# Values projection regrouped: 512-column units split over the contraction, one PSUM bank per token tile, with new bank tables and waits

A Trainium2 kernel in raw Bass, reviewed for correctness before it was run.

## The reference

~~~python
import math
import jax, jax.numpy as jnp
from jax import lax
import numpy as np
D_MODEL = 1024
BATCH = 1
SEQ = 1024
DEPTH = 1
DEC_BATCH = 8
DEC_SEQ = 8
PAST_LEN = 8192
PAGE_SIZE = 128
H_A = 4
DK_A = D_MODEL // 16
DV_A = D_MODEL // 8
GATE_RANK = 16
GATE_NORM = 16.0
H_B = 4
DK_B = D_MODEL // 8
DV_B = D_MODEL // 8
D_FF = -(-8 * D_MODEL // (3 * 256)) * 256
CHUNK = 32
EPS = 1e-6
SPLIT_SIZES = (H_A * DK_A, H_A * DK_A, H_A * DV_A, H_A * DV_A, GATE_RANK,
               H_B * DK_B, H_B * DK_B, H_B * DV_B, H_B * DV_B)
D_IN = sum(SPLIT_SIZES)
kernel_name = "hymba_gla_hgrn2_step"
def rmsnorm(x, g):
    xf = x.astype(jnp.float32)
    y = xf * lax.rsqrt(jnp.mean(xf * xf, axis=-1, keepdims=True) + EPS) * g.astype(jnp.float32)
    return y.astype(x.dtype)
def head_rmsnorm(o, g):
    return o * lax.rsqrt(jnp.mean(o * o, axis=-1, keepdims=True) + EPS) * g.astype(jnp.float32)
def chunk_gated_linear(q, k, v, log_a, s0):
    B, T, H, K = q.shape
    n = -(-T // CHUNK)
    pad = n * CHUNK - T
    f32 = jnp.float32
    q, k, v, log_a = (t.astype(f32) for t in (q, k, v, log_a))
    if pad:
        pw = ((0, 0), (0, pad), (0, 0), (0, 0))
        q, k, v, log_a = (jnp.pad(t, pw) for t in (q, k, v, log_a))
    def to_chunks(t):
        return t.reshape(B, n, CHUNK, H, t.shape[-1]).transpose(1, 0, 3, 2, 4)
    qc, kc, vc = to_chunks(q), to_chunks(k), to_chunks(v)
    bc = jnp.cumsum(to_chunks(log_a), axis=3)
    mask = jnp.tril(jnp.ones((CHUNK, CHUNK), dtype=bool))
    def step(S, xs):
        qi, ki, vi, bi = xs
        q_in = qi * jnp.exp(bi)
        k_in = ki * jnp.exp(-bi)
        att = jnp.where(mask, jnp.einsum('bhtk,bhsk->bhts', q_in, k_in), 0.0)
        o = jnp.einsum('bhtk,bhkv->bhtv', q_in, S) + jnp.einsum('bhts,bhsv->bhtv', att, vi)
        b_last = bi[:, :, -1:, :]
        S = jnp.exp(b_last[:, :, 0, :])[..., None] * S + jnp.einsum(
            'bhsk,bhsv->bhkv', ki * jnp.exp(b_last - bi), vi)
        return S, o
    S, o = lax.scan(step, s0.astype(f32), (qc, kc, vc, bc))
    o = o.transpose(1, 0, 3, 2, 4).reshape(B, n * CHUNK, H, -1)[:, :T]
    return o, S
def mixer(h, s_gla, s_hgrn, w_in, w_a2, b_a, lb, onorm_a, onorm_b, w_o):
    B, T, _ = h.shape
    idx, acc = [], 0
    for s in SPLIT_SIZES[:-1]:
        acc += s
        idx.append(acc)
    p = h @ w_in
    qa, ka, va, ga, lra, qb, fb, ib, gb = jnp.split(p.astype(jnp.float32), idx, axis=-1)
    qa = qa.reshape(B, T, H_A, DK_A) * (DK_A ** -0.5)
    ka = ka.reshape(B, T, H_A, DK_A)
    va = va.reshape(B, T, H_A, DV_A)
    log_alpha = jax.nn.log_sigmoid(lra @ w_a2.astype(jnp.float32) + b_a.astype(jnp.float32)) / GATE_NORM
    log_alpha = log_alpha.reshape(B, T, H_A, DK_A)
    oa, sa = chunk_gated_linear(qa, ka, va, log_alpha, s_gla)
    oa = head_rmsnorm(oa, onorm_a) * jax.nn.silu(ga.reshape(B, T, H_A, DV_A))
    qb = jax.nn.silu(qb.reshape(B, T, H_B, DK_B))
    f = lb + (1.0 - lb) * jax.nn.sigmoid(fb.reshape(B, T, H_B, DK_B))
    kb = 1.0 - f
    ib = ib.reshape(B, T, H_B, DV_B)
    ob, sb = chunk_gated_linear(qb, kb, ib, jnp.log(f), s_hgrn)
    ob = head_rmsnorm(ob, onorm_b) * jax.nn.silu(gb.reshape(B, T, H_B, DV_B))
    o = jnp.concatenate([oa.reshape(B, T, H_A * DV_A), ob.reshape(B, T, H_B * DV_B)], axis=-1)
    return o.astype(h.dtype) @ w_o, sa, sb
def swiglu(h, w1, w3, w2):
    return (jax.nn.silu(h @ w1) * (h @ w3)) @ w2
def trunk(x, s_gla, s_hgrn, norm_mix, w_in, w_a2, b_a, lb_all, onorm_a, onorm_b, w_o,
          norm_ffn, w1, w3, w2, norm_final):
    sa_list, sb_list = [], []
    for l in range(DEPTH):
        lb = lb_all[l].reshape(H_B, DK_B)
        m, sa, sb = mixer(rmsnorm(x, norm_mix[l]), s_gla[l], s_hgrn[l], w_in[l], w_a2[l], b_a[l],
                          lb, onorm_a[l], onorm_b[l], w_o[l])
        x = x + m
        x = x + swiglu(rmsnorm(x, norm_ffn[l]), w1[l], w3[l], w2[l])
        sa_list.append(sa)
        sb_list.append(sb)
    return rmsnorm(x, norm_final), jnp.stack(sa_list), jnp.stack(sb_list)
def setup_inputs(seed: int = 0) -> dict:
    key = jax.random.key(seed)
    ks = jax.random.split(key, 20)
    f32 = jnp.float32
    nrm = lambda k, shape, s: jax.random.normal(k, shape, f32) * s
    return {
        "x_prompt": nrm(ks[0], (BATCH, SEQ, D_MODEL), 1.0),
        "x_sample": nrm(ks[1], (DEC_BATCH, DEC_SEQ, D_MODEL), 1.0),
        "state_gla": nrm(ks[2], (DEPTH, DEC_BATCH, H_A, DK_A, DV_A), 2.0),
        "state_hgrn": nrm(ks[3], (DEPTH, DEC_BATCH, H_B, DK_B, DV_B), 0.5),
        "norm_mix": 1.0 + nrm(ks[4], (DEPTH, D_MODEL), 0.02),
        "w_in": nrm(ks[5], (DEPTH, D_MODEL, D_IN), D_MODEL ** -0.5),
        "w_a2": nrm(ks[6], (DEPTH, GATE_RANK, H_A * DK_A), GATE_RANK ** -0.5),
        "b_a": nrm(ks[7], (DEPTH, H_A * DK_A), 0.01),
        "lb_param": nrm(ks[8], (DEPTH + 1, H_B * DK_B), 1.0),
        "onorm_a": 1.0 + nrm(ks[9], (DEPTH, DV_A), 0.02),
        "onorm_b": 1.0 + nrm(ks[10], (DEPTH, DV_B), 0.02),
        "w_o": nrm(ks[11], (DEPTH, D_MODEL, D_MODEL), D_MODEL ** -0.5),
        "norm_ffn": 1.0 + nrm(ks[12], (DEPTH, D_MODEL), 0.02),
        "w1": nrm(ks[13], (DEPTH, D_MODEL, D_FF), D_MODEL ** -0.5),
        "w3": nrm(ks[14], (DEPTH, D_MODEL, D_FF), D_MODEL ** -0.5),
        "w2": nrm(ks[15], (DEPTH, D_FF, D_MODEL), D_FF ** -0.5),
        "norm_final": 1.0 + nrm(ks[16], (D_MODEL,), 0.02),
    }
def reference(x_prompt, x_sample, state_gla, state_hgrn, norm_mix, w_in, w_a2, b_a, lb_param,
              onorm_a, onorm_b, w_o, norm_ffn, w1, w3, w2, norm_final):
    lb_all = jnp.cumsum(jax.nn.softmax(lb_param.astype(jnp.float32), axis=0), axis=0)
    zeros_a = jnp.zeros((DEPTH, BATCH, H_A, DK_A, DV_A), jnp.float32)
    zeros_b = jnp.zeros((DEPTH, BATCH, H_B, DK_B, DV_B), jnp.float32)
    weights = (norm_mix, w_in, w_a2, b_a, lb_all, onorm_a, onorm_b, w_o, norm_ffn, w1, w3, w2, norm_final)
    y_prompt, sa_p, sb_p = trunk(x_prompt, zeros_a, zeros_b, *weights)
    y_sample, sa_s, sb_s = trunk(x_sample, state_gla, state_hgrn, *weights)
    return (y_prompt, y_sample, sa_p, sb_p, sa_s, sb_s)
_drawn_inputs = setup_inputs
def setup_inputs(seed=0):
    import zlib
    import numpy as np
    out = dict(_drawn_inputs(seed))
    spreads = {}
    factors = {'b_a': 8.0, 'onorm_a': 6.138, 'onorm_b': 6.118, 'norm_ffn': 4.385, 'norm_final': 2.863}
    for name, (base, spread) in spreads.items():
        noise = np.random.default_rng([zlib.crc32(name.encode()), seed]).standard_normal(out[name].shape)
        drawn = base * np.exp(spread * noise) if base else spread * noise
        out[name] = __import__('jax').numpy.asarray(drawn.astype(out[name].dtype))
    for name, factor in factors.items():
        out[name] = (out[name] * factor).astype(out[name].dtype)
    return out
~~~

## The kernel before

This version passed the check below.

Parts that the change does not touch are left out, as marked.

~~~python
from contextlib import ExitStack
import concourse.bass as bass
from concourse import mybir
F32 = mybir.dt.float32
F32R = mybir.dt.float32r
U32 = mybir.dt.uint32
ACT = mybir.ActivationFunctionType
ALU = mybir.AluOpType
P = 128
D = 1024
KT_D = D // P
SEQ = 1024
HALF = 512
SB, ST = 8, 8
NS = SB * ST
NTOK = SEQ + NS
HA, KA = 4, 64
HB = 4
NH = HA + HB
V = 128
RANK = 16
RANK2 = 2 * RANK
SLOTS = HA // 2 + HB
DFF = 2816
GROUPS = DFF // 256
CH = 32
SC = 128
NSC = HALF // SC
NCH = SC // CH
EPS = 1e-6
GATE_NORM = 16.0
A_UNITS, V_UNITS, G_UNITS, O_UNITS = 6, 4, 4, 4
L_UNIT = A_UNITS
L_SIZE = KT_D * RANK2
V0_UNIT = L_UNIT + 1
G0_UNIT = V0_UNIT + V_UNITS
O0_UNIT = G0_UNIT + G_UNITS
HALF_UNITS = O0_UNIT + O_UNITS
F0_UNIT = 2 * HALF_UNITS
A_TILES = 2 * (A_UNITS + G_UNITS)
QT, KTL, GT = 0, SLOTS, 2 * SLOTS
FT = KTL + HA // 2
C_ID, C_ONE, C_CAUSAL = 0, 128, 256
C_M32 = 384
C_SMASK = C_M32 + SLOTS * SC
C_BMASK = C_SMASK + NS
C_ALL = C_BMASK + SB
C_M8 = C_ALL
C_STORED = C_M8 + SLOTS * NS
V_GMIX, V_GFFN, V_BA, V_LB, V_ONA, V_ONB, V_ALL = 0, 8, 16, 18, 26, 27, 28
PLACE = [4, 5, 6, 7, 0, 1, 2, 3, 8]
FF_CHUNKS = [(0, 384), (384, 384), (768, 320)]
def half_tiles(h):
    tiles = [(PLACE[4 * h + j], P, j * P) for j in range(4)]
    return tiles + [(8, NS, HALF)] if h == 0 else tiles
OUT_TILES = [0, 1, 2, 3, 4, 5, 8, 6, 7]
FINAL_TILES = [0, 1, 2, 3, 4, 5, 6, 8, 7]
ORDER = [0, 2, 4, 5, 1, 3, 6, 7]
A_PLACES = [(g, at, ORDER[4 * g + at]) for at in (0, 1) for g in (0, 1)]
B_PLACES = [(g, at, ORDER[4 * g + at]) for g in (0, 1) for at in (2, 3)]
S_ORDER = [4, 5, 2, 3, 0, 1]
S_PIECES = [[1, 0, 0, 1, 1], [1, 1, 1, 0, 0]]
S_PLACES = [[0, 2, 1, 3], [4, 5, 6, 7]]
G_COLS = [[(0, 256), (256, 256 + NS)], [(0, HALF)]]
G_PIECES = [[(2, 4, 2, 2), (0, 3, 2, 4), (0, 3, 2, 4), (0, 4, 0, 0)],
            [(1, 1, 1, 2), (0, 1, 1, 2), (0, 1, 1, 2), (0, 3, 0, 0)]]
def g_pieces(h, c, at):
    done = sum(sum(G_PIECES[h][m]) for m in range(c)) + sum(G_PIECES[h][c][:at])
    return range(done, done + G_PIECES[h][c][at])
def g_piece(h, n):
    part = n % 2
    q = n // 2 % len(G_COLS[h])
    g, ft = divmod(n // 2 // len(G_COLS[h]), 2)
    return g, ft, q, part
def g_ended(h, c):
    ends = [(g + 1) * 4 * len(G_COLS[h]) - 1 for g in range(G_UNITS)]
    return [g for at in range(4) for n in g_pieces(h, c, at) for g in range(G_UNITS) if n == ends[g]]
def g_bank(h, g, ft, q):
    return 4 + 2 * ft + q if h == 0 else (6, 4)[g % 2] + ft
def o_bank(h, r):
    return (4, 0)[r % 2] if h == 0 else (4, 6)[r % 2]
def piece(m):
    return S_ORDER[2 * (m // 2):2 * (m // 2) + 2], [(2 * (m % 2), 7), (2 * (m % 2) + 1, 3)]
def head_place(n):
    return (n // 2, KA * (n % 2), KA) if n < HA else (n - HA + HA // 2, 0, P)
def build(nc, x_prompt, x_sample, state_gla, state_hgrn, wstream_a, wstream_l, wstream_b, wstream_f,
          consts, pvec, w_a2, norm_final,
          y_prompt, y_sample, new_gla_p, new_hgrn_p, new_gla_s, new_hgrn_s):
    with ExitStack() as ctx:
        def sem(name):
            return ctx.enter_context(nc.semaphore(name))
        def tensor(scope, name, shape, dt=F32):
            return scope.enter_context(nc.sbuf_tensor(name, shape, dt))
        con = tensor(ctx, "con", [P, C_ALL])
        pv = tensor(ctx, "pv", [P, V_ALL])
        wa2 = tensor(ctx, "wa2", [RANK2, HA * KA])
        x_res = tensor(ctx, "x_res", [P, 9, D])
        raw0 = tensor(ctx, "raw0", [P, 2048])
        whi = [tensor(ctx, f"whi{s}", [P, 2048], F32R) for s in range(2)]
        wlo = [tensor(ctx, f"wlo{s}", [P, 2048], F32R) for s in range(2)]
        small = tensor(ctx, "small", [P, 88])
        ms = small[:, 0:9]
# ... lines 103 to 171 left out
        ps = ctx.enter_context(nc.psum_tensor("ps", [P, 8, 512], F32))
# ... lines 173 to 245 left out
        def _(sp):
# ... lines 247 to 286 left out
            for h in range(2):
                u0 = h * HALF_UNITS
                for r in range(O0_UNIT):
# ... lines 290 to 292 left out
                    if u == 2:
                        sp.dma_start(con[:, C_M32:], consts[:, C_M32:C_ALL]).then_inc(c_ld, 16)
                        sp.dma_start(m8, consts[:, C_M8:]).then_inc(c_ld, 16)
                        for part in range(2):
                            sp.dma_start(wa2[part * RANK:(part + 1) * RANK, :], w_a2).then_inc(c_ld, 16)
                    if r < A_UNITS:
                        load_unit(u, wstream_a[r])
# ... lines 300 to 309 left out
                if h == 0:
                    sp.wait_ge(used, O0_UNIT)
                    sp.wait_ge(ev_v, G0_UNIT + 2)
                    for b in range(SB):
                        sp.dma_start(val_p[32 * (b % 4):32 * (b % 4) + ST, b // 4, :],
                                     val[b * ST:(b + 1) * ST, 4, :]).then_inc(s_vp, 16)
                sp.wait_ge(att_pe, 2 * (u_chunks(h)))
                sp.wait_ge(pool_k, u_chunks(h))
                if h == 0:
# ... lines 319 to 321 left out
                    for j in range(4):
                        t = 4 + j
                        sp.dma_start(val[:, j, :], x_prompt[t * P:(t + 1) * P, :]).then_inc(x_ld[3], 16)
                    load_o(u0, 2)
                    store_sample_states([0, 1])
# ... lines 327 to 352 left out
            for n, t in enumerate(FINAL_TILES):
# ... lines 354 to 358 left out
                else:
                    for q in range(2):
                        sp.wait_ge(yf_done, n + 1 + q)
                        cols = slice(512 * q, 512 * (q + 1))
                        sp.dma_start(y_prompt[t * P:(t + 1) * P, cols], x_res[:, PLACE[t], cols]).then_inc(out_st, 16)
            sp.wait_ge(out_st, 2 * 16 * NH + 16 * 10)
        def act_copies_before(u):
            h, r = divmod(u, HALF_UNITS)
            return G0_UNIT * h + min(r, G0_UNIT)
        def slot_of(u):
            return u % 2 if u < F0_UNIT else (u - F0_UNIT) % 3
        IN_HALVES = [0, V0_UNIT, HALF_UNITS + V0_UNIT]
# ... lines 371 to 373 left out
        def _(pool):
# ... lines 375 to 377 left out
            for h in range(2):
# ... lines 379 to 382 left out
                nc.gpsimd.tensor_copy(hi, lo).then_inc(paired, 1)
                pool.wait_ge(ev_v, HALF_UNITS * h + L_UNIT + 3)
                pool.wait_ge(ev_a, 2 + act_copies_before(HALF_UNITS * h + L_UNIT))
                parts = [p_main[:, :, 0:2, :]] + ([p_samp[:, 0:2, :]] if h == 0 else [])
                for part in parts:
# ... lines 388 to 460 left out
        N_STAGES = 4
# ... lines 462 to 493 left out
        def _(act):
            act.preload_act_table_set("natural_log_exp_and_others")
            def split_hi(u):
# ... lines 497 to 505 left out
                if u in IN_HALVES:
                    first = 1024
                    nc.scalar.activation(whi[s][:, 0:first], raw_of(u)[:, 0:first], ACT.Copy).then_inc(half_done, 1)
                nc.scalar.activation(whi[s][:, first:size], raw_of(u)[:, first:size], ACT.Copy).then_inc(hi_done, 1)
            def inverse_root(stat, to, ln_sem, count, done):
                rows = stat.shape[0]
# ... lines 512 to 514 left out
            def squares(n):
# ... lines 516 to 521 left out
                if n == 3:
                    act.wait_ge(ev_v, F0_UNIT + 2)
                cnt = tiles_before(n)
                for m, (place, rows, x, scratch) in enumerate(main + ([samp] if samp else [])):
# ... lines 526 to 535 left out
            def first_squares(group):
# ... lines 537 to 546 left out
                inverse_root(ms[0:rows, place:place + num], rs[0:rows, place:place + num],
                             lnms_done, group + 1, rs_done)
            def first_hi(p, kk):
                act.wait_ge(tr_done, 4 * p + kk + 1)
                for e in range(2):
                    k = 2 * kk + e
# ... lines 553 to 570 left out
            def fold(scratch):
                nc.scalar.activation(scratch, x_res[NS:P, 8, :], ACT.Copy).then_inc(fold_act, 1)
            def out_hi(C):
                c = C % NSC
                act.wait_ge(og_dve, C + 1)
                nc.scalar.activation(pr_main[:, c, GT:GT + NH, :], p_main[:, c, 0:NH, :],
                                     ACT.Copy).then_inc(oh_act, 1)
            def exps(C):
                c, j = C % NSC, C % 2
# ... lines 580 to 631 left out
            def copy_o(C):
                c = C % NSC
                act.wait_ge(o_pe, 2 * (C + 1))
                for g in range(2):
                    o = ps[:, g, :].rearrange("p (n t) -> p n t", n=4)
                    nc.scalar.activation(p_main[:, c, 4 * g:4 * g + 4, :], o, ACT.Copy).then_inc(o_act, 1)
                    nc.scalar.activation(sum_place(C, g), o, ACT.Square).then_inc(osq_act, 1)
            act.sem_inc(ev_a, 2)
            for h in range(2):
                u0 = HALF_UNITS * h
                bc = (h == 0)
                def evacuate(i, e):
# ... lines 644 to 653 left out
                    else:
                        src = ps[:, b0, :].rearrange("p (c o t) -> p c o t", c=NSC, o=1)
                        last = nc.scalar.activation(p_main[:, :, bass.ds(tile, 1), :], src, ACT.Copy)
                    last.then_inc(ev_a, 1)
                if h == 0:
                    act.wait_ge(eps_set, 1)
                    first_squares(0)
                    split_hi(0)
                    act.wait_ge(pv_ld, 16)
                    for kk in range(4):
                        first_hi(0, kk)
                    first_squares(1)
                    split_hi(1)
                    first_squares(2)
                    for kk in range(4):
                        first_hi(1, kk)
                    turned_hi(0, KT_D)
                    act.wait_ge(lb_v, 1)
                    nc.scalar.activation(lbw[:, 0:2, :], lbw[:, 0:2, :], ACT.Exp).then_inc(lb_e, 1)
                    evacuate(0, 0)
                    split_hi(2)
                    evacuate(0, 1)
                else:
                    act.wait_ge(used, u0)
                    act.wait_ge(ev_v, HALF_UNITS + 2)
                    fold(val[0:NS, 4, :])
                with act.Fori(1 - h, A_UNITS // 2) as i:
                    for e in range(2):
                        u = u0 + e
                        s = slot_of(u + 1)
                        act.wait_ge(raw0_ld, i * 32 + 16 * (u + 1))
                        nc.scalar.activation(whi[s][:], raw0[:], ACT.Copy).then_inc(hi_done, 1)
                        evacuate(i, e)
                u = u0 + L_UNIT
                split_hi(u + 1)
                act.wait_ge(used, u + 1)
                nc.scalar.activation(lr_t[h][:, 0:256], ps[0:RANK2, 4 * (u % 2), 0:256], ACT.Copy).then_inc(ev_a, 1)
                def split_after(v):
                    split_hi(u0 + V0_UNIT + v + 1)
                def values(v):
                    u = u0 + V0_UNIT + v
                    act.wait_ge(used, u + 1)
                    for t in range(2):
                        last = nc.scalar.activation(val[:, t, 256 * v:256 * (v + 1)],
                                                    ps[:, 4 * (u % 2), 256 * t:256 * (t + 1)], ACT.Copy)
                    last.then_inc(ev_a, 1)
                split_after(0)
                act.wait_ge(ev_v, u0 + L_UNIT + 3)
                act.wait_ge(ev_a, 2 + act_copies_before(u0 + V0_UNIT))
                parts = [p_main[:, :, FT:FT + HB, :]] + ([p_samp[:, FT:FT + HB, :]] if bc else [])
                for part in parts:
                    nc.scalar.activation(part, part, ACT.Sigmoid).then_inc(sig_done, 1)
                parts = [p_main[:, :, 2:6, :]] + ([p_samp[:, 2:6, :]] if bc else [])
                for part in parts:
                    nc.scalar.activation(part, part, ACT.Silu)
                values(0)
                split_after(1)
                values(1)
                act.preload_act_table_set("natural_log_exp_and_others")
                split_after(2)
                act.wait_ge(z_dve, h + 1)
                if bc:
                    act.wait_ge(z_s_dve, 1)
                azs = [(az_m, b_main[:, :, 0:2, :])] + ([(az_s, b_samp[:, 0:2, :])] if bc else [])
                base = 0 if h == 0 else 2
                for n, (az, z) in enumerate(azs):
                    nc.scalar.activation(az, z, ACT.Abs).then_inc(az_done, 1)
                    act.wait_ge(az_done, base + n + 1)
                    nc.scalar.activation(az, az, ACT.Exp, scale=-1.0).then_inc(aze_done, 1)
                    act.wait_ge(aze_done, base + n + 1)
                    nc.scalar.activation(az, az, ACT.Ln, bias=ones[:, 0:1]).then_inc(azl_done, 1)
                act.wait_ge(f_done, h + 1)
                nc.scalar.activation(b_main[:, :, 2:6, :], p_main[:, :, FT:FT + HB, :], ACT.Ln).then_inc(lnf_done, 1)
                if bc:
                    nc.scalar.activation(b_samp[:, 2:6, :], p_samp[:, FT:FT + HB, :], ACT.Ln).then_inc(lnf_done, 1)
# ... lines 729 to 735 left out
                for c in range(NSC):
                    C = C0 + c
# ... lines 738 to 744 left out
                    nc.scalar.activation(kT_st[:, 4:6, :], ps[:, 3, 0:256].rearrange("p (s t) -> p s t", s=2),
                                         ACT.Copy).then_inc(kt_act, 1)
                    if c + 1 < NSC:
                        exps(C + 1)
# ... lines 749 to 774 left out
                if h == 0:
# ... lines 776 to 778 left out
                    nc.scalar.activation(skT_p[:, :, 4:6, :], ps[:, 3, :].rearrange("p (g s t) -> p g s t", g=2, s=2),
                                         ACT.Copy).then_inc(s_tc, 1)
                    act.wait_ge(gt_dve, 2 * G_UNITS)
                    act.wait_ge(kv_pe, NSC)
# ... lines 783 to 788 left out
                    nc.scalar.activation(o_tok[:, :, 0:HA:2, :], ps[:, 2, :].rearrange("p (g n v) -> p g n v", g=2, n=2),
                                         ACT.Copy).then_inc(s_tok_act, 1)
                    act.wait_ge(s_tok, 2)
                    nc.scalar.activation(o_tok[:, 0, HA:NH, :], ps[:, 3, :].rearrange("p (n v) -> p n v", n=HB),
                                         ACT.Copy).then_inc(s_tok_act, 1)
                    out_hi(NSC - 1)
                    act.wait_ge(s_o, 1)
                    for g in range(2):
                        so = ps[:, g, 0:4 * NS].rearrange("p (n t) -> p n t", n=4)
                        nc.scalar.activation(s_tiles(g), by_two(so), ACT.Copy).then_inc(s_ocp, 1)
                        nc.scalar.activation(sum_place(0, g, True), so, ACT.Square).then_inc(s_osq, 1)
                if h == 1:
# ... lines 801 to 807 left out
                for r in range(O_UNITS):
                    if r:
                        split_hi(u0 + O0_UNIT + r + 1)
                    if r == 0:
                        if h == 1:
                            squares(2)
                        else:
                            act.wait_ge(s_og, 1)
                            nc.scalar.activation(pr_att[:, :, 0, :], p_samp[:, 0:NH, :],
                                                 ACT.Copy).then_inc(oh_act, 1)
                    for k in turns_at(h, r):
                        if k is not None:
# ... lines 820 to 825 left out
            def split_w2(i):
                act.wait_ge(raw0_ld, i * 32 + 16 * (F0_UNIT + 2))
                nc.scalar.activation(whi[2][:], raw0[:], ACT.Copy).then_inc(hi_done, 1)
            def split_next(i):
                act.wait_ge(raw0_ld, i * 32 + 16 * (F0_UNIT + 3))
                nc.scalar.activation(whi[0][:], raw0[:], ACT.Copy).then_inc(hi_done, 1)
                act.wait_ge(raw1_ld, i * 16 + 16)
                nc.scalar.activation(whi[1][:], raw1[:], ACT.Copy).then_inc(hi_done, 1)
            def ffn_group(i):
                for st in range(6):
# ... lines 836 to 839 left out
            act.wait_ge(used, F0_UNIT)
            nc.scalar.activation(whi[1][:], raw0[:], ACT.Copy).then_inc(hi_done, 1)
            squares(3)
            silu(0, 0)
# ... lines 844 to 879 left out
        def _(dve):
            def split_lo(u):
# ... lines 882 to 890 left out
                nc.vector.tensor_tensor(wlo[s][:, first:size], raw_of(u)[:, first:size],
                                        whi[s][:, first:size].bitcast(F32), ALU.subtract).then_inc(lo_done, 1)
            def scale(n):
                main, samp = stage_parts(n)[:2]
# ... lines 895 to 898 left out
            def first_scale(group):
                dve.wait_ge(rs_done, group + 1)
                for place, rows, x, scratch in first_tiles(group):
                    nc.vector.tensor_scalar(scratch, x, rs[0:rows, place:place + 1], None,
                                            ALU.mult).then_inc(xn_done, 1)
            def first_lo(p, kk):
                dve.wait_ge(th_done, 4 * p + kk + 1)
                for e in range(2):
                    k, cols = 2 * kk + e, slice(256 * p, 256 * (p + 1))
# ... lines 908 to 1035 left out
            for h in range(2):
                u0 = HALF_UNITS * h
                bc = (h == 0)
                def evacuate(i, e):
# ... lines 1040 to 1049 left out
                    else:
                        src = ps[:, b0, :].rearrange("p (c o t) -> p c o t", c=NSC, o=1)
                        last = nc.vector.tensor_copy(p_main[:, :, bass.ds(tile, 1), :], src)
                    last.then_inc(ev_v, 1)
                if h == 0:
                    first_scale(0)
# ... lines 1056 to 1079 left out
                    nc.vector.tensor_scalar(omlb, lb, -1.0, 1.0, ALU.mult, ALU.add).then_inc(lb_v, 1)
                    dve.wait_ge(lb_v, 5)
                    evacuate(0, 1)
                else:
                    fold(1, val[0:NS, 4, :])
                    nc.vector.memset(x_res[NS:P, 8, :], 0.0)
                with dve.Fori(1 - h, A_UNITS // 2) as i:
                    for e in range(2):
                        u = u0 + e
                        s = slot_of(u + 1)
                        dve.wait_ge(hi_done, i * 2 + (u + 2))
                        nc.vector.tensor_tensor(wlo[s][:], raw0[:], whi[s][:].bitcast(F32),
                                                ALU.subtract).then_inc(lo_done, 1)
                        evacuate(i, e)
                u = u0 + L_UNIT
                split_lo(u + 1)
                dve.wait_ge(used, u + 1)
                w = 256 + half(h)
                nc.vector.tensor_copy(lr_t[h][:, 256:256 + w], ps[0:RANK2, 4 * (u % 2) + 1, 0:w]).then_inc(ev_v, 1)
                def values(v):
                    u = u0 + V0_UNIT + v
                    if v < 2:
                        split_lo(u + 1)
                    dve.wait_ge(used, u + 1)
                    for t in range(2, 5 if bc else 4):
                        rows = P if t < 4 else NS
                        last = nc.vector.tensor_copy(
                            val[0:rows, t, 256 * v:256 * (v + 1)],
                            ps[0:rows, 4 * (u % 2) + t // 2, 256 * (t % 2):256 * (t % 2 + 1)])
                    last.then_inc(ev_v, 1)
                values(0)
                for p in range(2):
                    dve.wait_ge(z_pe, 2 * h + p + 1)
                    last = nc.vector.tensor_scalar(
                        b_main[:, :, p, :], ps[:, 3 + 4 * p, :].rearrange("p (c t) -> p c t", c=NSC),
                        pv[:, V_BA + p:V_BA + p + 1], None, ALU.add)
                last.then_inc(z_dve, 1)
                dve.wait_ge(sig_done, 2 if h == 0 else 3)
                for n in range(HB):
                    fs = [p_main[:, :, FT + n, :]] + ([p_samp[:, FT + n, :]] if bc else [])
                    for f in fs:
                        last = nc.vector.tensor_scalar(f, f, omlb[:, n:n + 1], lb[:, n:n + 1], ALU.mult, ALU.add)
                last.then_inc(f_done, 1)
                values(1)
                if bc:
                    dve.wait_ge(z_s_pe, 1)
                    for p in range(2):
                        last = nc.vector.tensor_scalar(b_samp[:, p, :], ps[:, 3, p * NS:(p + 1) * NS],
                                                       pv[:, V_BA + p:V_BA + p + 1], None, ALU.add)
                    last.then_inc(z_s_dve, 1)
                split_lo(u0 + V0_UNIT + 3)
                dve.wait_ge(azl_done, 2 if h == 0 else 3)
                zs = [(b_main[:, :, 0:2, :], az_m)] + ([(b_samp[:, 0:2, :], az_s)] if bc else [])
                for z, l in zs:
                    last = nc.vector.scalar_tensor_tensor(out=z, in0=z, scalar=0.0, in1=l, op0=ALU.min,
                                                          op1=ALU.subtract)
                last.then_inc(la_done, 1)
                dve.wait_ge(la_done, h + 1)
                for z, _ in zs:
# ... lines 1139 to 1141 left out
                def cumsum(c):
                    if c < NSC:
                        b = b_main[:, c].rearrange("p s t -> p (s t)")
                        nc.vector.tensor_tensor_scan(b, m32, b, 0.0, ALU.mult, ALU.add).then_inc(b_done, 1)
                    else:
# ... lines 1147 to 1168 left out
                for c in range(NSC):
                    C = C0 + c
# ... lines 1171 to 1244 left out
                for r in range(O_UNITS):
# ... lines 1246 to 1276 left out
                    for t in order:
# ... lines 1278 to 1280 left out
                        last = nc.vector.tensor_tensor(
                            x, ps[:, o_bank(h, r) + t // 2, 256 * (t % 2):256 * (t % 2 + 1)], x, ALU.add)
                    last.then_inc(ev_v, 1)
            def lo_of(slot, raw, count):
                dve.wait_ge(hi_done, count)
# ... lines 1286 to 1358 left out
        def _(pe):
            def three(out, a_hi, a_lo, b_hi, b_lo, first, last):
                nc.tensor.matmul(out, a_hi, b_hi, start=first, stop=False)
                nc.tensor.matmul(out, a_hi, b_lo, start=False, stop=False)
                return nc.tensor.matmul(out, a_lo, b_hi, start=False, stop=last)
            def both(out, a, b_hi, b_lo, first, last):
                nc.tensor.matmul(out, a, b_hi, start=first, stop=False)
                return nc.tensor.matmul(out, a, b_lo, start=False, stop=last)
            def first_turn(p, kk):
                pe.wait_ge(xn_done, 2 * p + 2)
                if p:
                    pe.wait_ge(tl_done, kk + 1)
                for e in range(2):
                    k = 2 * kk + e
# ... lines 1373 to 1398 left out
            for h in range(2):
# ... lines 1400 to 1441 left out
                with pe.Fori(1 - h, A_UNITS // 2) as i:
                    for e in range(2):
                        u = u0 + e
                        pe.wait_ge(lo_done, i * 2 + (u + 1))
                        pe.wait_ge(ev_v, i * 2 + (u + 1))
                        pe.wait_ge(ev_a, i * 2 + (G0_UNIT * h + e + 1))
                        s = slot_of(u)
                        w_hi = whi[s][:].rearrange("p (k n) -> p k n", k=KT_D)
                        w_lo = wlo[s][:].rearrange("p (k n) -> p k n", k=KT_D)
                        for ft in range(2):
                            for q, (col, w) in enumerate(chunks):
                                for k in range(KT_D):
                                    a, b = slice(ft * P, (ft + 1) * P), slice(col, col + w)
                                    last = three(ps[:, 4 * (u % 2) + 2 * ft + q, 0:w],
                                                 w_hi[:, k, a], w_lo[:, k, a], h_hi[:, k, b], h_lo[:, k, b],
                                                 k == 0, k == KT_D - 1)
                        last.then_inc(used, 1)
                u = u0 + L_UNIT
                s = slot_of(u)
                pe.wait_ge(lo_done, u + 1)
                pe.wait_ge(ev_v, u + 1)
                pe.wait_ge(ev_a, 2 + act_copies_before(u - 1))
                pe.wait_ge(paired, h + 1)
                w = whi[s][:, 0:L_SIZE].rearrange("p (k n) -> p k n", k=KT_D)
                for q, (col, width) in enumerate([(0, 256), (256, 256 + half(h))]):
                    for k in range(KT_D):
                        last = both(ps[0:RANK2, 4 * (u % 2) + q, 0:width], w[:, k], h_hi[:, k, col:col + width],
                                    h_lo[:, k, col:col + width], k == 0, k == KT_D - 1)
                last.then_inc(used, 1)
                def token_major(r):
                    u = u0 + r
                    s = slot_of(u)
                    pe.wait_ge(lo_done, u + 1)
                    pe.wait_ge(ev_v, u + 1)
                    pe.wait_ge(ev_a, 2 + act_copies_before(u - 1))
                    w_hi = whi[s][:].rearrange("p (k n) -> p k n", k=KT_D)
                    w_lo = wlo[s][:].rearrange("p (k n) -> p k n", k=KT_D)
                    for t, (_, rows, col) in enumerate(half_tiles(h)):
                        for k in range(KT_D):
                            a = slice(col, col + rows)
                            last = three(ps[0:rows, 4 * (u % 2) + t // 2, 256 * (t % 2):256 * (t % 2 + 1)],
                                         h_hi[:, k, a], h_lo[:, k, a], w_hi[:, k], w_lo[:, k],
                                         k == 0, k == KT_D - 1)
                    last.then_inc(used, 1)
                token_major(V0_UNIT)
                pe.wait_ge(ev_a, 2 + act_copies_before(u0 + V0_UNIT))
                pe.wait_ge(ev_v, u0 + V0_UNIT + 2)
                if h == 0:
                    pe.wait_ge(c_ld, 64)
                for p in range(2):
                    nc.tensor.matmul(ps[:, 3 + 4 * p, :], wa2[:, p * P:(p + 1) * P], lr_t[h][:, 0:HALF],
                                     start=True, stop=True).then_inc(z_pe, 1)
                token_major(V0_UNIT + 1)
                if h == 0:
                    pe.wait_ge(z_dve, 1)
                    for p in range(2):
                        last = nc.tensor.matmul(ps[:, 3, p * NS:(p + 1) * NS], wa2[:, p * P:(p + 1) * P],
                                                lr_t[0][:, HALF:HALF + NS], start=True, stop=True)
                    last.then_inc(z_s_pe, 1)
                token_major(V0_UNIT + 2)
                token_major(V0_UNIT + 3)
                def gates(c, at):
                    for n in g_pieces(h, c, at):
                        g, ft, q, part = g_piece(h, n)
                        u = u0 + G0_UNIT + g
                        s = slot_of(u)
                        if ft == 0 and q == 0 and part == 0:
                            pe.wait_ge(lo_done, u + 1)
                        if h == 0 and g == 0:
                            pe.wait_ge(ev_a, 2 + act_copies_before(u - 1))
                            pe.wait_ge(ev_v, u + 1)
                        elif h == 0:
                            pe.wait_ge(gt_dve, 2 * (g - 1) + ft + 1)
                        elif g < 2:
                            pe.wait_ge(ev_a, 2 + act_copies_before(u0 + G0_UNIT))
                            pe.wait_ge(ev_v, u0 + G0_UNIT + 2)
                        else:
                            pe.wait_ge(gt_dve, 2 * G_UNITS + 2 * (g - 2) + ft + 1)
                        w_hi = whi[s][:].rearrange("p (k n) -> p k n", k=KT_D)
                        w_lo = wlo[s][:].rearrange("p (k n) -> p k n", k=KT_D)
                        a = slice(ft * P, (ft + 1) * P)
                        col, w = G_COLS[h][q]
                        for k in range(part * KT_D // 2, (part + 1) * KT_D // 2):
                            last = three(ps[:, g_bank(h, g, ft, q), 0:w], w_hi[:, k, a], w_lo[:, k, a],
                                         h_hi[:, k, col:col + w], h_lo[:, k, col:col + w], k == 0, k == KT_D - 1)
                        if q == len(G_COLS[h]) - 1 and part == 1:
                            last.then_inc(used if ft else gp_pe, 1)
# ... lines 1529 to 1533 left out
                def o_tile(r, t):
# ... lines 1535 to 1537 left out
                    if t == 0:
# ... lines 1539 to 1544 left out
                        else:
                            pe.wait_ge(ev_v, u + 1)
                    if r == 0:
                        pe.wait_ge(ol_dve, split_count(C0 + t) if t < 4 else NSC + 1)
# ... lines 1549 to 1561 left out
                for c in range(NSC):
                    C = C0 + c
# ... lines 1564 to 1566 left out
                    if c == 0:
                        pe.wait_ge(ev_a, 2 + act_copies_before(u0 + G0_UNIT))
                        pe.wait_ge(ev_v, u0 + G0_UNIT + 2)
                    else:
                        pe.wait_ge(st_done, C)
# ... lines 1572 to 1760 left out
            def outputs(i):
                pe.wait_ge(lo_done, i * 3 + (F0_UNIT + 3))
                for n, t in enumerate(OUT_TILES):
                    if n % 3 == 0:
                        pe.wait_ge(gl_done, i * 6 + (2 * (n // 3) + 4))
                    for q in range(2):
# ... lines 1767 to 1769 left out
                        for k in range(2):
                            b = slice(512 * q, 512 * (q + 1))
                            if t < 8:
                                a = slice(t * P, (t + 1) * P)
                                last = three(o, g_hi[:, k, a], g_lo[:, k, a], w2_hi[:, k, b], w2_lo[:, k, b],
                                             k == 0, k == 1)
                            else:
# ... lines 1777 to 1779 left out
            pe.wait_ge(lo_done, F0_UNIT + 1)
            pe.wait_ge(ev_v, F0_UNIT + 1)
            pe.wait_ge(tl_done, turns_before(3))
            w1_step(0)
            w1_step(1)
            pe.wait_ge(lo_done, F0_UNIT + 2)
            w3_step(0)
            pe.wait_ge(ev_v, F0_UNIT + 2)
            for k in range(4):
                turn(3, k)
            w3_step(1, 0, 3)
            for k in range(4, KT_D):
                turn(3, k)
            w3_step(1, 3)
            pe.wait_ge(tl_done, turns_before(N_STAGES))
            hidden(0, range(2, 6))
            outputs(0)
            with pe.Fori(1, GROUPS - 1) as i:
                pe.wait_ge(lo_done, i * 3 + (F0_UNIT + 2))
                hidden(i, range(6))
                outputs(i)
            pe.wait_ge(lo_done, (GROUPS - 1) * 3 + (F0_UNIT + 2))
            hidden(GROUPS - 1, range(6))
            outputs(GROUPS - 1)
def _layout(inputs):
    import numpy as np
    f = {k: np.asarray(v) for k, v in inputs.items()}
    w_in = f["w_in"][0]
    starts = np.cumsum([0, HA * KA, HA * KA, HA * V, HA * V, RANK, HB * P, HB * P, HB * V])
    qa, ka, va, ga, lra, qb, fb, ib, gb = (int(s) for s in starts)
    def unit(w, rows, first, cols):
        part = w[:, first:first + cols]
        return np.ascontiguousarray(part.reshape(rows // P, P, cols).transpose(1, 0, 2)).reshape(P, -1)
    gate = [w_in[:, c + V * m:c + V * (m + 1)] for c, m in
            [(ga, n) if n < HA else (gb, n - HA) for n in ORDER]]
    wstream_a = np.stack([unit(w_in, D, c, 256) for c in (qa, qb, qb + 256, ka, fb, fb + 256)]
                         + [unit(np.concatenate(gate[m:m + 2], axis=1), D, 0, 256) for m in range(0, NH, 2)])
    low = w_in[:, lra:lra + RANK].reshape(KT_D, P, RANK).transpose(1, 0, 2)
    low = np.concatenate([low, low], axis=2)
    v_cols = [va, va + 256, ib, ib + 256]
    w_o = f["w_o"][0].reshape(NH, V, D)[ORDER].reshape(NH * V, D)
    wstream_b = np.stack([unit(w_in, D, c, 256) for c in v_cols] + [unit(w_o, D, 256 * j, 256) for j in range(4)])
    w1, w3, w2 = f["w1"][0], f["w3"][0], f["w2"][0]
    wstream_f = np.stack([part for i in range(GROUPS) for part in (
        unit(w1, D, 256 * i, 256), unit(w3, D, 256 * i, 256), unit(w2[256 * i:256 * (i + 1)], 256, 0, D))])
    consts = np.zeros((P, C_STORED), np.float32)
    pos = np.arange(SC)
    consts[:, C_ID:C_ID + P] = np.eye(P)
    consts[:, C_ONE:C_ONE + P] = 1
    consts[:, C_CAUSAL:C_CAUSAL + P] = pos[:, None] <= pos[None, :]
    consts[:, C_M32:C_M32 + SLOTS * SC] = np.tile(pos % CH != 0, SLOTS)
    tok = np.arange(NS)
    consts[:, C_M8:C_M8 + SLOTS * NS] = np.tile(tok % ST != 0, SLOTS)
    same = tok[:, None] // ST == tok[None, :] // ST
    consts[0:NS, C_SMASK:C_SMASK + NS] = same & (tok[:, None] <= tok[None, :])
    consts[0:NS, C_BMASK:C_BMASK + SB] = tok[:, None] // ST == np.arange(SB)[None, :]
    def cols(v):
        return v.reshape(-1, P).T
    pvec = np.concatenate([cols(f["norm_mix"][0]), cols(f["norm_ffn"][0]), cols(f["b_a"][0]),
                           cols(f["lb_param"][0]), cols(f["lb_param"][1]), cols(f["onorm_a"][0]),
                           cols(f["onorm_b"][0])], axis=1)
    arrays = {
        "x_prompt": f["x_prompt"][0], "x_sample": f["x_sample"].reshape(NS, D),
        "state_gla": f["state_gla"][0], "state_hgrn": f["state_hgrn"][0],
        "wstream_a": wstream_a, "wstream_l": low.reshape(P, -1), "wstream_b": wstream_b, "wstream_f": wstream_f,
        "consts": consts, "pvec": pvec, "w_a2": f["w_a2"][0], "norm_final": f["norm_final"],
    }
    return {k: np.ascontiguousarray(v) for k, v in arrays.items()}
_OUTS = [("y_prompt", (SEQ, D)), ("y_sample", (NS, D)),
         ("new_gla_p", (HA, KA, V)), ("new_hgrn_p", (HB, P, V)),
         ("new_gla_s", (SB, HA, KA, V)), ("new_hgrn_s", (SB, HB, P, V))]
def kernel(**inputs):
# ... lines 1852 to 1855 left out
    args = [nc.dram_tensor(f"in_{k}", a.shape, mybir.dt.from_np(a.dtype), kind="ExternalInput").ap()
            for k, a in arrays.items()]
    args += [nc.dram_tensor(f"out_{k}", s, F32, kind="ExternalOutput").ap() for k, s in _OUTS]
# ... lines 1859 to 1864 left out
~~~

## The change

The four values units of each half become two pairs. Each unit carries 512 columns and half of the contraction, so a matmul streams 512 moving columns instead of 256 and each token tile fills one whole PSUM bank. The accumulation group stays open over both units of a pair. Evacuation happens once per pair with full-bank copies, and the first unit of a pair only bumps `ev_a` and `ev_v` so the existing counts still hold. `V_BANKS` and `Z_BANKS` place the groups around the gate pre-activations, and new waits in `token_major` guard the reused banks.

~~~diff
--- before.py
+++ after.py
@@ -63,8 +63,10 @@
 S_PLACES = [[0, 2, 1, 3], [4, 5, 6, 7]]
 G_COLS = [[(0, 256), (256, 256 + NS)], [(0, HALF)]]
 G_PIECES = [[(2, 4, 2, 2), (0, 3, 2, 4), (0, 3, 2, 4), (0, 4, 0, 0)],
             [(1, 1, 1, 2), (0, 1, 1, 2), (0, 1, 1, 2), (0, 3, 0, 0)]]
+V_BANKS = [[(4, 5, 6, 7, 2), (0, 1, 3, 4, 5)], [(0, 1, 2, 6), (4, 5, 3, 7)]]
+Z_BANKS = [(3, 1), (3, 7)]
 def g_pieces(h, c, at):
     done = sum(sum(G_PIECES[h][m]) for m in range(c)) + sum(G_PIECES[h][c][:at])
     return range(done, done + G_PIECES[h][c][at])
 def g_piece(h, n):
@@ -692,11 +694,14 @@
                     split_hi(u0 + V0_UNIT + v + 1)
                 def values(v):
                     u = u0 + V0_UNIT + v
                     act.wait_ge(used, u + 1)
+                    if v % 2 == 0:
+                        act.sem_inc(ev_a, 1)
+                        return
+                    cols = slice(256 * (v - 1), 256 * (v + 1))
                     for t in range(2):
-                        last = nc.scalar.activation(val[:, t, 256 * v:256 * (v + 1)],
-                                                    ps[:, 4 * (u % 2), 256 * t:256 * (t + 1)], ACT.Copy)
+                        last = nc.scalar.activation(val[:, t, cols], ps[:, V_BANKS[h][v // 2][t], :], ACT.Copy)
                     last.then_inc(ev_a, 1)
                 split_after(0)
                 act.wait_ge(ev_v, u0 + L_UNIT + 3)
                 act.wait_ge(ev_a, 2 + act_copies_before(u0 + V0_UNIT))
@@ -1100,19 +1105,21 @@
                     u = u0 + V0_UNIT + v
                     if v < 2:
                         split_lo(u + 1)
                     dve.wait_ge(used, u + 1)
+                    if v % 2 == 0:
+                        dve.sem_inc(ev_v, 1)
+                        return
+                    cols = slice(256 * (v - 1), 256 * (v + 1))
                     for t in range(2, 5 if bc else 4):
                         rows = P if t < 4 else NS
-                        last = nc.vector.tensor_copy(
-                            val[0:rows, t, 256 * v:256 * (v + 1)],
-                            ps[0:rows, 4 * (u % 2) + t // 2, 256 * (t % 2):256 * (t % 2 + 1)])
+                        last = nc.vector.tensor_copy(val[0:rows, t, cols], ps[0:rows, V_BANKS[h][v // 2][t], :])
                     last.then_inc(ev_v, 1)
                 values(0)
                 for p in range(2):
                     dve.wait_ge(z_pe, 2 * h + p + 1)
                     last = nc.vector.tensor_scalar(
-                        b_main[:, :, p, :], ps[:, 3 + 4 * p, :].rearrange("p (c t) -> p c t", c=NSC),
+                        b_main[:, :, p, :], ps[:, Z_BANKS[h][p], :].rearrange("p (c t) -> p c t", c=NSC),
                         pv[:, V_BA + p:V_BA + p + 1], None, ALU.add)
                 last.then_inc(z_dve, 1)
                 dve.wait_ge(sig_done, 2 if h == 0 else 3)
                 for n in range(HB):
@@ -1473,24 +1480,34 @@
                     s = slot_of(u)
                     pe.wait_ge(lo_done, u + 1)
                     pe.wait_ge(ev_v, u + 1)
                     pe.wait_ge(ev_a, 2 + act_copies_before(u - 1))
-                    w_hi = whi[s][:].rearrange("p (k n) -> p k n", k=KT_D)
-                    w_lo = wlo[s][:].rearrange("p (k n) -> p k n", k=KT_D)
+                    w_hi = whi[s][:].rearrange("p (k n) -> p k n", k=KT_D // 2)
+                    w_lo = wlo[s][:].rearrange("p (k n) -> p k n", k=KT_D // 2)
+                    pair, part = divmod(r - V0_UNIT, 2)
                     for t, (_, rows, col) in enumerate(half_tiles(h)):
-                        for k in range(KT_D):
+                        if pair == 1 and part == 0:
+                            if t == 1:
+                                pe.wait_ge(z_dve, h + 1)
+                            if t == 2 and h == 0:
+                                pe.wait_ge(z_s_dve, 1)
+                            if t == 3:
+                                pe.wait_ge(ev_a, 2 + act_copies_before(u))
+                                pe.wait_ge(ev_v, u + 2)
+                        for k in range(KT_D // 2):
+                            kk = part * KT_D // 2 + k
                             a = slice(col, col + rows)
-                            last = three(ps[0:rows, 4 * (u % 2) + t // 2, 256 * (t % 2):256 * (t % 2 + 1)],
-                                         h_hi[:, k, a], h_lo[:, k, a], w_hi[:, k], w_lo[:, k],
-                                         k == 0, k == KT_D - 1)
+                            last = three(ps[0:rows, V_BANKS[h][pair][t], :],
+                                         h_hi[:, kk, a], h_lo[:, kk, a], w_hi[:, k], w_lo[:, k],
+                                         kk == 0, kk == KT_D - 1)
                     last.then_inc(used, 1)
                 token_major(V0_UNIT)
                 pe.wait_ge(ev_a, 2 + act_copies_before(u0 + V0_UNIT))
                 pe.wait_ge(ev_v, u0 + V0_UNIT + 2)
                 if h == 0:
                     pe.wait_ge(c_ld, 64)
                 for p in range(2):
-                    nc.tensor.matmul(ps[:, 3 + 4 * p, :], wa2[:, p * P:(p + 1) * P], lr_t[h][:, 0:HALF],
+                    nc.tensor.matmul(ps[:, Z_BANKS[h][p], :], wa2[:, p * P:(p + 1) * P], lr_t[h][:, 0:HALF],
                                      start=True, stop=True).then_inc(z_pe, 1)
                 token_major(V0_UNIT + 1)
                 if h == 0:
                     pe.wait_ge(z_dve, 1)
@@ -1806,8 +1823,11 @@
     f = {k: np.asarray(v) for k, v in inputs.items()}
     w_in = f["w_in"][0]
     starts = np.cumsum([0, HA * KA, HA * KA, HA * V, HA * V, RANK, HB * P, HB * P, HB * V])
     qa, ka, va, ga, lra, qb, fb, ib, gb = (int(s) for s in starts)
+    def values_unit(m):
+        c = v_cols[2 * (m // 2)]
+        return unit(w_in[D // 2 * (m % 2):D // 2 * (m % 2 + 1)], D // 2, c, 512)
     def unit(w, rows, first, cols):
         part = w[:, first:first + cols]
         return np.ascontiguousarray(part.reshape(rows // P, P, cols).transpose(1, 0, 2)).reshape(P, -1)
     gate = [w_in[:, c + V * m:c + V * (m + 1)] for c, m in
@@ -1817,9 +1837,9 @@
     low = w_in[:, lra:lra + RANK].reshape(KT_D, P, RANK).transpose(1, 0, 2)
     low = np.concatenate([low, low], axis=2)
     v_cols = [va, va + 256, ib, ib + 256]
     w_o = f["w_o"][0].reshape(NH, V, D)[ORDER].reshape(NH * V, D)
-    wstream_b = np.stack([unit(w_in, D, c, 256) for c in v_cols] + [unit(w_o, D, 256 * j, 256) for j in range(4)])
+    wstream_b = np.stack([values_unit(m) for m in range(V_UNITS)] + [unit(w_o, D, 256 * j, 256) for j in range(4)])
     w1, w3, w2 = f["w1"][0], f["w3"][0], f["w2"][0]
     wstream_f = np.stack([part for i in range(GROUPS) for part in (
         unit(w1, D, 256 * i, 256), unit(w3, D, 256 * i, 256), unit(w2[256 * i:256 * (i + 1)], 256, 0, D))])
     consts = np.zeros((P, C_STORED), np.float32)
~~~

## The check

The check is the build for the chip, then a run in the instruction-level simulator with its race detector on. The run must end, and the outputs must be finite and agree with the reference within bounds. The ways it can end:

A. it passes
B. a data race: two accesses to the same memory (SBUF, PSUM or DRAM) that nothing orders, a PSUM bank conflict among them
C. a semaphore race: a wait that different increments can meet, or an increment or clear that is not ordered with a wait and can change what the wait sees
D. deadlock or hang: instructions wait on each other for ever, whether the build finds the cycle, the simulator stops, or the run times out
E. NaN or inf turns up in an output or on the way
F. wrong values: finite, but they differ from the reference by more than the check allows
G. a read of memory that was never written or still holds another tile's data, or an access out of bounds
H. the build refuses the kernel: no space, an operand or instruction that the hardware rules do not allow, or a check of the builder such as low-precision accumulation
I. the chip stops the program with an error

## The review, before the run

The counters start at 2 and rise by one per unit (`ev_a` not for the gate and output units). Unit numbers for h = 0 are L = 6, values = 7..10 and first gate unit = 11; for h = 1 they are L = 25, values = 26..29 and first gate unit = 30.

**Layout, safe.** `values_unit(m)` takes rows 0..511 or 512..1023 and 512 columns from `va` or `ib`, stored as [128, 4, 512]. `kk = part * KT_D // 2 + k` matches that. `cols` is 0:512 for v = 1 and 512:1024 for v = 3. Each output is 512 fp32, exactly one bank.

**Open groups, safe.** Start is `kk == 0` and stop is `kk == 7`. Between the two parts of pair 0 only the z matmuls run, in banks 3 and 1 (h = 0) or 3 and 7 (h = 1), which pair 0 does not use. By the Trainium skill's PSUM page, a start clears bits only in its own bank.

**Pair 0 banks, safe.** For h = 0, unit 7 needs `ev_v` ≥ 8 and `ev_a` ≥ 8, so units 0..5 are out. Banks 4..7 (unit 5) and 2 (unit 4) are therefore free. Z bank 1 held L, and both L evacuations are waited for at 9. For h = 1, banks 0 and 2 (unit 24), 6 (unit 23) and 1 (last output unit) are covered by `ev_v` ≥ 27 and, for bank 0, `ev_a` ≥ 19.

**Pair 1 entry, safe.** For h = 0, bank 0 is L's. Bank 1 waits `z_dve` and bank 3 waits `z_s_dve`. Banks 4 and 5 wait at t = 3 for 11 on both counters, which is the copy of pair 0. For h = 1, banks 3 and 7 are behind `z_dve` ≥ 2, and banks 4 and 5 held L.

**Deadlock, none found.** `z_s_dve` follows DVE `values(1)`, which needs `used` ≥ 9, and PE has signalled that by then. Nothing in that chain needs unit 9.

**Bare increments.** On ACT, `act.sem_inc(ev_a, 1)` for v = 0 follows a wait on `ev_a` ≥ 9, so it is ordered after L's copy. For v = 2, `used` ≥ 10 implies PE saw 11 on both counters. On DVE with v = 0 nothing visible orders `dve.sem_inc(ev_v, 1)` after L's `tensor_copy(lr_t...)` increment, because `used` ≥ 8 needs only `ev_v` ≥ 8. The skill's PSUM page says sequencer-only work does not wait for earlier engine instructions to complete. The wait for 9 before the z matmuls could in principle be met by the wrong increment. Whether the detector separates the two is unclear.

**Pair 1 exit, least trusted.** For h = 0, `g_bank` puts gate unit 0 in banks 4..7, its first two pieces in bank 4. Its guard is unchanged: `pe.wait_ge(ev_a, 2 + act_copies_before(u - 1))` and `pe.wait_ge(ev_v, u + 1)`, both 12. Before the change, 12 meant unit 9 had been copied out, and unit 9 owned banks 4..6.

Now the twelfth count is the bare increment after `used` ≥ 10, and it evacuates nothing. Banks 4 and 5 hold tiles t = 3 and t = 4 of pair 1 until DVE's `values(3)`, which raises `ev_v` to 13.

A gate matmul released at 12 would overwrite bank 4, with start set, while DVE has yet to read `ps[0:rows, V_BANKS[h][v // 2][t], :]`. The wait on `lo_done` ≥ 12 would help only if DVE splits unit 11 after `values(3)`. The usual pattern splits the next unit before evacuating the current one.

What could save it is the chunk loop's `c == 0` wait for 13. `G_PIECES[0][0]` gives two pieces to place 0, and only in chunk 0. That looks like filler issued before this wait, in the three lines left out above it. The separate, weaker guard inside `gates` points the same way. For h = 1 the guard is the full count, so bank 7 is safe there.

**Numerics.** The k order of the accumulation is unchanged, so there is no concern.

Chances: A 30%, B 46%, C 13%, D 3%, E 1%, F 4%, G 1%, H 1%, I 1%.

Forecast: B

## The result

The version failed with a semaphore race.

~~~text
SemaphoreRace: DVE (I-1555) increments semaphore 131:unit_evacuated_dve from 9 to 10 and is not ordered after Pool (I-270)'s wait for it >= 9, which can be met by DVE (I-1551) (incremented it to 9) and also by this update: on hardware the wait may pass after either.
~~~

## The repair

A later version passed the same check. Against the failing version:

~~~diff
--- before.py
+++ after.py
@@ -688,26 +688,25 @@
                         evacuate(i, e)
                 u = u0 + L_UNIT
                 split_hi(u + 1)
                 act.wait_ge(used, u + 1)
                 nc.scalar.activation(lr_t[h][:, 0:256], ps[0:RANK2, 4 * (u % 2), 0:256], ACT.Copy).then_inc(ev_a, 1)
                 def split_after(v):
                     split_hi(u0 + V0_UNIT + v + 1)
                 def values(v):
                     u = u0 + V0_UNIT + v
+                    if v % 2 == 0:
+                        return
                     act.wait_ge(used, u + 1)
-                    if v % 2 == 0:
-                        act.sem_inc(ev_a, 1)
-                        return
                     cols = slice(256 * (v - 1), 256 * (v + 1))
                     for t in range(2):
                         last = nc.scalar.activation(val[:, t, cols], ps[:, V_BANKS[h][v // 2][t], :], ACT.Copy)
-                    last.then_inc(ev_a, 1)
+                    last.then_inc(ev_a, 2)
                 split_after(0)
                 act.wait_ge(ev_v, u0 + L_UNIT + 3)
                 act.wait_ge(ev_a, 2 + act_copies_before(u0 + V0_UNIT))
                 parts = [p_main[:, :, FT:FT + HB, :]] + ([p_samp[:, FT:FT + HB, :]] if bc else [])
                 for part in parts:
                     nc.scalar.activation(part, part, ACT.Sigmoid).then_inc(sig_done, 1)
                 parts = [p_main[:, :, 2:6, :]] + ([p_samp[:, 2:6, :]] if bc else [])
                 for part in parts:
                     nc.scalar.activation(part, part, ACT.Silu)
@@ -1099,27 +1098,26 @@
                 u = u0 + L_UNIT
                 split_lo(u + 1)
                 dve.wait_ge(used, u + 1)
                 w = 256 + half(h)
                 nc.vector.tensor_copy(lr_t[h][:, 256:256 + w], ps[0:RANK2, 4 * (u % 2) + 1, 0:w]).then_inc(ev_v, 1)
                 def values(v):
                     u = u0 + V0_UNIT + v
                     if v < 2:
                         split_lo(u + 1)
+                    if v % 2 == 0:
+                        return
                     dve.wait_ge(used, u + 1)
-                    if v % 2 == 0:
-                        dve.sem_inc(ev_v, 1)
-                        return
                     cols = slice(256 * (v - 1), 256 * (v + 1))
                     for t in range(2, 5 if bc else 4):
                         rows = P if t < 4 else NS
                         last = nc.vector.tensor_copy(val[0:rows, t, cols], ps[0:rows, V_BANKS[h][v // 2][t], :])
-                    last.then_inc(ev_v, 1)
+                    last.then_inc(ev_v, 2)
                 values(0)
                 for p in range(2):
                     dve.wait_ge(z_pe, 2 * h + p + 1)
                     last = nc.vector.tensor_scalar(
                         b_main[:, :, p, :], ps[:, Z_BANKS[h][p], :].rearrange("p (c t) -> p c t", c=NSC),
                         pv[:, V_BA + p:V_BA + p + 1], None, ALU.add)
                 last.then_inc(z_dve, 1)
                 dve.wait_ge(sig_done, 2 if h == 0 else 3)
                 for n in range(HB):
@@ -1473,20 +1471,21 @@
                 for q, (col, width) in enumerate([(0, 256), (256, 256 + half(h))]):
                     for k in range(KT_D):
                         last = both(ps[0:RANK2, 4 * (u % 2) + q, 0:width], w[:, k], h_hi[:, k, col:col + width],
                                     h_lo[:, k, col:col + width], k == 0, k == KT_D - 1)
                 last.then_inc(used, 1)
                 def token_major(r):
                     u = u0 + r
                     s = slot_of(u)
                     pe.wait_ge(lo_done, u + 1)
-                    pe.wait_ge(ev_v, u + 1)
-                    pe.wait_ge(ev_a, 2 + act_copies_before(u - 1))
+                    if r < V0_UNIT + 2:
+                        pe.wait_ge(ev_v, u0 + V0_UNIT + 1)
+                        pe.wait_ge(ev_a, 2 + act_copies_before(u0 + V0_UNIT - 1))
                     w_hi = whi[s][:].rearrange("p (k n) -> p k n", k=KT_D // 2)
                     w_lo = wlo[s][:].rearrange("p (k n) -> p k n", k=KT_D // 2)
                     pair, part = divmod(r - V0_UNIT, 2)
                     for t, (_, rows, col) in enumerate(half_tiles(h)):
                         if pair == 1 and part == 0:
                             if t == 1:
                                 pe.wait_ge(z_dve, h + 1)
                             if t == 2 and h == 0:
                                 pe.wait_ge(z_s_dve, 1)
~~~

## Which parts matter

Each of these was run through the same check:

- the repair without its part at lines 1482 to 1483 (from `pe.wait_ge(ev_v, u + 1)`) of the failing version: passed the check
- only the part of the repair at lines 1108 to 1111 (from `dve.wait_ge(used, u + 1)`) of the failing version: deadlocked ("DeadlockException: Deadlock detected! / simulate(): machine quiescent with 42 timeline(s) still parked — deadlock: /   core 0 I-1592: parked on SemWait { wait: SyncWait { sync_type: semaphore, id: 127, ant_name: Some("weights_hi"), wait_mode: sem_ge_imm, wait_value: Some(12), wait_reg: None }, receive_overhead_ns: 7 }")
- the repair without its part at lines 697 to 700 (from `act.wait_ge(used, u + 1)`) of the failing version: failed with a data race ("PsumBankConflict: PSUM bank conflict (core 0): PE WRITE(ps) and the earlier Activation READ(ps) both use PSUM bank 0, partitions 0-31, and nothing orders them: the earlier instruction is Activation instruction #88 and engine PE is only synchronized with Activation instructions through #87. Two engines may not access one 2048-byte PSUM bank within the same 32-partition quadrant at the same time, reads included and whether or not their bytes overlap (here partitions 0-127 on Activation and 0-31 on PE): the bank is one single-ported RAM per partition and th")
- the repair without its part at lines 704 to 704 (from `last.then_inc(ev_a, 1)`) of the failing version: deadlocked ("DeadlockException: Deadlock detected! / simulate(): machine quiescent with 8 timeline(s) still parked — deadlock: /   core 0 I-1584: parked on SemWait { wait: SyncWait { sync_type: semaphore, id: 127, ant_name: Some("weights_hi"), wait_mode: sem_ge_imm, wait_value: Some(12), wait_reg: None }, receive_overhead_ns: 7 }")
- the repair without its part at lines 1116 to 1116 (from `last.then_inc(ev_v, 1)`) of the failing version: deadlocked ("DeadlockException: Deadlock detected! / simulate(): machine quiescent with 43 timeline(s) still parked — deadlock: /   core 0 I-1584: parked on SemWait { wait: SyncWait { sync_type: semaphore, id: 127, ant_name: Some("weights_hi"), wait_mode: sem_ge_imm, wait_value: Some(12), wait_reg: None }, receive_overhead_ns: 7 }")
- only the part of the repair at lines 697 to 700 (from `act.wait_ge(used, u + 1)`) of the failing version: failed with a semaphore race, as before

## Why

**The fault.** The first unit of a pair no longer evacuates anything, so for it DVE's `values` copies nothing out and raises the counter with `dve.sem_inc(ev_v, 1)`. That increment is attached to no engine instruction. By the Trainium skill's PSUM page, semaphore operations run on the sequencer, which waits only for earlier engine instructions to be dispatched, not completed.

Count for h = 0. After units 0 to 5, `ev_v` is 8. The low-rank copy, `nc.vector.tensor_copy(lr_t[h][:, 256:256 + w], ...).then_inc(ev_v, 1)`, takes it to 9. In `values(0)`, u = 7, and the bare increment takes it to 10. These are the message's two updates, "(incremented it to 9)" and "from 9 to 10".

Between them stand `split_lo(u + 1)`, whose waits are left out, and `dve.wait_ge(used, u + 1)`, which is `used` ≥ 8; the message says that either update can meet the wait, so neither orders them. PE reaches 8 after unit 7, whose guard is `ev_v` ≥ 8. So `used` ≥ 8 proves the evacuations up to unit 5 and says nothing about the low-rank copy. On hardware the bare increment may be the one that makes 9.

Pool's `pool.wait_ge(ev_v, HALF_UNITS * h + L_UNIT + 3)` is a wait for 9, so either update can meet it. The code before the change made 10 by a `tensor_copy` on the same engine. That increment came with completion, behind the earlier copy's, and it passed.

**What the repair does.** On DVE, lines 1108 to 1111 drop the bare increment, and line 1116 gives both counts to the pair's last copy with `last.then_inc(ev_v, 2)`. The counter now goes 9, 11, 13, each step at the completion of a DVE copy. This cures the ordering and does not merely silence the check.

- The two DVE lines belong together. With only 1108 to 1111 the reported race is gone, but the run deadlocks. The same happens with the whole repair except 1116.
- In both, `values(1)` leaves `ev_v` at 10. PE, in unit 9 at t == 3, waits for `pe.wait_ge(ev_v, u + 2)`, that is 11, and unit 10 comes after that in PE's code. DVE's next increment is in `values(3)`, behind `used` ≥ 11, which only PE's unit 10 gives. So PE waits for DVE and DVE waits for PE.
- The quoted waiter on `weights_hi` ≥ 12 fits as a consequence; the lines that link it are left out.

**The ACT lines.** Lines 697 to 700 alone leave the race as before. Lines 697 to 700 and 704 must match each other.

- Without 704, `ev_a` reaches only 10 where PE needs 11, and the run deadlocks.
- Without 697 to 700, `ev_a` runs 9, 10, 12, 13, 15. PE's chunk-loop wait for 13 is then met by a bare increment before the second pair is copied out of banks 0 and 1. That fits the reported conflict on bank 0, although the record does not name Activation instruction #88.

The DVE pair alone, with ACT as in the failing version, was not run. In that form ACT waits for `ev_a` ≥ 9 before its first bare increment, so the same fault is not visible there.

**Not needed.** The rewritten entry waits at 1482 to 1483 have nothing to do with the fault: the repair without them passed. With counts 9, 11, 13 the old waits for 10 and 11 are both met by the pair 0 copy.

**Not settled.** Whether the gate matmuls would also have raced on bank 4 in the failing version. Their wait for 12 could be met by the second bare increment. The repair closes that too, because `ev_v` now goes from 11 to 13.

## On a chip

By the code and the Trainium skill's PSUM page, the harm is possible: PE's wait for `ev_v` ≥ 9 could pass while the low-rank copy is in flight, and the z matmuls would then read an unfinished `lr_t` and, for h = 0, write bank 1 while DVE reads it, which that page gives as `PSUM_COLLISION`. The bare increment also waits for all of unit 7's matmuls, so the copy would have to be unusually late; no chip run is shown.

## The review in hindsight

The review named the cause but chose another letter. It wrote: "On DVE with v = 0 nothing visible orders `dve.sem_inc(ev_v, 1)` after L's `tensor_copy(lr_t...)` increment, because `used` ≥ 8 needs only `ev_v` ≥ 8." That is the fault, with the right numbers and the right reason.

The step that went wrong is "Whether the detector separates the two is unclear", after which C got 13%. The rule the review had just cited, that sequencer work does not wait for engine work to complete, already means that either update can make 9. That is the definition of a wait that different increments can meet.

The review looked only at PE's wait. `pool.wait_ge(ev_v, HALF_UNITS * h + L_UNIT + 3)` and `act.wait_ge(ev_v, u0 + L_UNIT + 3)` are printed and, for h = 0, also wait for exactly 9.

The forecast B rested on the gate guard, which depends on lines left out and comes later in the program. The ambiguous 9 was largely derivable from printed lines, and came first, so it should have weighed more. The count behind the gate suspicion, that the increment to 12 evacuates nothing, was correct, and no run shows whether the race would have followed.

## What to carry to other kernels

When a change drops work but keeps its count with a bare `sem_inc`, check whether that increment can overtake an earlier completion increment on the same semaphore. List every engine that waits for the value in between, not only the engine being edited. Prefer to put the missing counts on a later engine instruction with `then_inc(sem, 2)`, and recount every wait: the partial repairs here deadlocked when the count fell one short and raced on a PSUM bank when it ran over.
